# A change to a kernel

A Trainium2 kernel in Tile. Each change is traced through the code before it is run; then its result is given, and at the end why.

## The inputs

From the reference program:

~~~python
D_MODEL = 2048
BATCH = 1
SEQ = 256
DEPTH = 2
N_HEADS = 16
HEAD_DIM = D_MODEL // N_HEADS
D_FF = 4 * D_MODEL
N_META = 16
BLOCK = 128
N_A_LAYERS = DEPTH // 2
N_B_LAYERS = DEPTH - N_A_LAYERS
RMS_EPS = 1e-6
FGATE_BIAS_LO = 1.0
FGATE_BIAS_HI = 6.0
kernel_name = "yoco_fox_stickbreak_hybrid"
_drawn_inputs = setup_inputs
def setup_inputs(seed: int = 0) -> dict:
    key = jax.random.key(seed)
    ks = jax.random.split(key, 16)
    f32 = jnp.float32
    d_in_scale = D_MODEL ** -0.5
    x = jax.random.normal(ks[0], (BATCH, SEQ, D_MODEL), f32)
    meta_tokens = jax.random.normal(ks[1], (N_META, D_MODEL), f32)
    norm_attn = 1.0 + 0.02 * jax.random.normal(ks[2], (DEPTH, D_MODEL), f32)
    norm_mlp = 1.0 + 0.02 * jax.random.normal(ks[3], (DEPTH, D_MODEL), f32)
    w_up = jax.random.normal(ks[4], (DEPTH, D_MODEL, D_FF), f32) * d_in_scale
    w_down = jax.random.normal(ks[5], (DEPTH, D_FF, D_MODEL), f32) * (D_FF ** -0.5)
    fox_w_in = jax.random.normal(ks[6], (N_A_LAYERS, D_MODEL, 3 * D_MODEL + N_HEADS), f32) * d_in_scale
    fox_b_f = (jnp.linspace(FGATE_BIAS_LO, FGATE_BIAS_HI, N_HEADS, dtype=f32)[None, :]
               + 0.1 * jax.random.normal(ks[7], (N_A_LAYERS, N_HEADS), f32))
    fox_w_o = jax.random.normal(ks[8], (N_A_LAYERS, D_MODEL, D_MODEL), f32) * d_in_scale
    kv_norm = 1.0 + 0.02 * jax.random.normal(ks[9], (D_MODEL,), f32)
    w_kv = jax.random.normal(ks[10], (D_MODEL, 2 * D_MODEL), f32) * d_in_scale
    sb_w_q = jax.random.normal(ks[11], (N_B_LAYERS, D_MODEL, D_MODEL), f32) * d_in_scale
    sb_w_o = jax.random.normal(ks[12], (N_B_LAYERS, D_MODEL, D_MODEL), f32) * d_in_scale
    final_norm = 1.0 + 0.02 * jax.random.normal(ks[13], (D_MODEL,), f32)
    return {"x": x, "meta_tokens": meta_tokens, "norm_attn": norm_attn, "norm_mlp": norm_mlp,
            "w_up": w_up, "w_down": w_down, "fox_w_in": fox_w_in, "fox_b_f": fox_b_f,
            "fox_w_o": fox_w_o, "kv_norm": kv_norm, "w_kv": w_kv, "sb_w_q": sb_w_q,
            "sb_w_o": sb_w_o, "final_norm": final_norm}
def setup_inputs(seed=0):
    import zlib
    import numpy as np
    out = dict(_drawn_inputs(seed))
    spreads = {}
    factors = {'norm_attn': 4.969, 'kv_norm': 6.2, 'final_norm': 7.708, 'norm_mlp': 3.262}
    for name, (base, spread) in spreads.items():
        noise = np.random.default_rng([zlib.crc32(name.encode()), seed]).standard_normal(out[name].shape)
        drawn = base * np.exp(spread * noise) if base else spread * noise
        out[name] = __import__('jax').numpy.asarray(drawn.astype(out[name].dtype))
    for name, factor in factors.items():
        out[name] = (out[name] * factor).astype(out[name].dtype)
    return out
~~~

## The kernel

This version passes the check below.

~~~python
import math
from contextlib import ExitStack
import concourse.bass as bass
import concourse.tile as tile
from concourse import mybir
from concourse._compat import with_exitstack
from concourse.masks import make_identity
F32 = mybir.dt.float32
F32R = mybir.dt.float32r
AF = mybir.ActivationFunctionType
ALU = mybir.AluOpType
AX = mybir.AxisListType
P = 128
D = 2048
NC = D // P
M = 16
S = 256
T = M + S
EPS = 1e-6
BIG = 1.0e30
QSCALE = 1.0 / math.sqrt(P)
N_FF = 4
ROWS = {0: (48, 368), M: (0, 320)}
SPAN = 6
XROW = 640
G_M0, G_KV, G_A1, G_M1, G_FIN = range(5)
G_A0 = None
@with_exitstack
def yoco_kernel(ctx: ExitStack, tc: tile.TileContext, hT_in, gains, b_f, w_f, w_qkv0, w_o0, w_up, w_dn,
                w_kv, w_q1, w_o1, outT):
    nc = tc.nc
    const = ctx.enter_context(tc.tile_pool(name="const", bufs=1))
    wraw = ctx.enter_context(tc.tile_pool(name="wraw", bufs=4))
    align = ctx.enter_context(tc.tile_pool(name="align", bufs=1))
    wspl = ctx.enter_context(tc.tile_pool(name="wspl", bufs=4))
    xs = ctx.enter_context(tc.tile_pool(name="xs", bufs=2))
    tmp = ctx.enter_context(tc.tile_pool(name="tmp", bufs=2))
    att = ctx.enter_context(tc.tile_pool(name="att", bufs=2))
    pacc = ctx.enter_context(tc.tile_pool(name="pacc", bufs=4, space=bass.MemoryType.PSUM))
    patt = ctx.enter_context(tc.tile_pool(name="patt", bufs=4, space=bass.MemoryType.PSUM))
    nc.scalar.preload_act_table_set("natural_log_exp_and_others")
    rows = const.tile([P, (1 + T) * NC], F32, name="rows")
    g_a0 = rows[:, :NC]
    hT = rows[:, NC:].rearrange("p (c t) -> p c t", c=NC)
    g_sb = const.tile([P, 5, NC], F32, name="g_sb")
    bf_sb = const.tile([NC, 1], F32, name="bf_sb")
    mean_w = const.tile([P, P], F32, name="mean_w")
    nc.vector.memset(mean_w, 1.0 / D)
    mean_r = const.tile([P, P], F32R, name="mean_r")
    nc.vector.tensor_copy(mean_r, mean_w)
    idle = patt.tile([P, 512], F32, tag="patt", name="idle")
    for _ in range(9):
        nc.tensor.matmul(idle[:, :P], mean_w, mean_w, start=True, stop=True)
    ident = const.tile([P, P], F32, name="ident")
    make_identity(nc, ident)
    maskA = const.tile([P, 416], F32, name="maskA")
    nc.gpsimd.memset(maskA, 0.0)
    nc.gpsimd.affine_select(out=maskA[:, 0:144], in_=maskA[:, 0:144], compare_op=ALU.is_ge, fill=BIG,
                            base=M, pattern=[[-1, 144]], channel_multiplier=1)
    nc.gpsimd.affine_select(out=maskA[:, 144:416], in_=maskA[:, 144:416], compare_op=ALU.is_ge, fill=BIG,
                            base=M + P, pattern=[[-1, T]], channel_multiplier=1)
    maskM = const.tile([P, 4, 32], F32, name="maskM")
    nc.gpsimd.memset(maskM, 0.0)
    nc.gpsimd.affine_select(out=maskM, in_=maskM, compare_op=ALU.is_ge, fill=BIG, base=0,
                            pattern=[[-32, 4], [-1, 32]], channel_multiplier=1)
    nc.gpsimd.affine_select(out=maskM, in_=maskM, compare_op=ALU.is_ge, fill=BIG, base=31,
                            pattern=[[32, 4], [0, 32]], channel_multiplier=-1)
    maskB = const.tile([P, 416], F32, name="maskB")
    nc.gpsimd.memset(maskB, 0.0)
    nc.gpsimd.affine_select(out=maskB[:, 0:144], in_=maskB[:, 0:144], compare_op=ALU.is_gt, fill=-BIG,
                            base=M, pattern=[[-1, 144]], channel_multiplier=1)
    nc.gpsimd.affine_select(out=maskB[:, 144:416], in_=maskB[:, 144:416], compare_op=ALU.is_gt, fill=-BIG,
                            base=M + P, pattern=[[-1, T]], channel_multiplier=1)
    maskD = const.tile([P, 8, M], F32, name="maskD")
    nc.gpsimd.memset(maskD, 1.0)
    nc.gpsimd.affine_select(out=maskD, in_=maskD, compare_op=ALU.is_ge, fill=0.0, base=0,
                            pattern=[[-M, 8], [0, M]], channel_multiplier=1)
    nc.gpsimd.affine_select(out=maskD, in_=maskD, compare_op=ALU.is_ge, fill=0.0, base=M - 1,
                            pattern=[[M, 8], [0, M]], channel_multiplier=-1)
    pad = align.tile([P, 16], F32, name="pad")
    nc.gpsimd.memset(pad, 0.0)
    class Split:
        def __init__(self, label, t0):
            n = T - t0
            self.t0 = t0
            rows = xs.tile([P, NC * XROW + 64], F32R, tag="x", name=f"x_{label}")
            hi, lo = ROWS[t0]
            o = min(hi, lo)
            rows = rows[:, o:o + NC * XROW].rearrange("p (c t) -> p c t", c=NC)
            self.hi, self.lo = (rows[:, :, k - o:k - o + n] for k in (hi, lo))
            if t0:
                self.wide = {}
                for name, k in (("hi", hi), ("lo", lo)):
                    nc.gpsimd.tensor_copy(rows[:, 0, k - o + n:k - o + n + SPAN], pad[:, :SPAN])
                    self.wide[name] = rows[:, 0, k - o:k - o + n + SPAN]
    def split_chunk(sp, gi, c):
        g = g_a0[:, c:c + 1] if gi is None else g_sb[:, gi, c:c + 1]
        if sp is xa and c == 0:
            nc.vector.tensor_scalar(sp.hi[:, c], hT[:, c, sp.t0:], g, None, op0=ALU.mult)
        else:
            nc.scalar.activation(sp.hi[:, c], hT[:, c, sp.t0:], AF.Copy, scale=g)
        nc.vector.scalar_tensor_tensor(out=sp.lo[:, c], in0=hT[:, c, sp.t0:], scalar=g,
                                       in1=sp.hi[:, c].bitcast(F32), op0=ALU.mult, op1=ALU.subtract)
    class Norm:
        def __init__(self, label, t0):
            self.label, self.t0 = label, t0
            self.acc = tmp.tile([P, T], F32, tag="ssq", bufs=1, name=f"ssq_{label}")
        def add(self, c):
            t0 = self.t0
            if c == 0:
                nc.scalar.activation(self.acc[:, t0:], hT[:, c, t0:], AF.Square)
                return
            sq = tmp.tile([P, T], F32, tag="sq", name=f"sq_{self.label}_{c}")
            nc.scalar.activation(sq[:, t0:], hT[:, c, t0:], AF.Square)
            nc.vector.tensor_tensor(out=self.acc[:, t0:], in0=self.acc[:, t0:], in1=sq[:, t0:], op=ALU.add)
        def finish(self):
            n = T - self.t0
            ps = patt.tile([P, 512], F32, tag="patt", name=f"pms_{self.label}")
            hi, lo = (tmp.tile([P, T], F32R, tag="sq", name=f"ss{x}_{self.label}")[:, :n] for x in ("h", "l"))
            nc.scalar.activation(hi, self.acc[:, self.t0:], AF.Copy)
            nc.vector.tensor_tensor(out=lo, in0=self.acc[:, self.t0:], in1=hi.bitcast(F32), op=ALU.subtract)
            nc.tensor.matmul(ps[:, :n], mean_r, hi, start=True, stop=False)
            nc.tensor.matmul(ps[:, :n], mean_r, lo, start=False, stop=True)
            a = tmp.tile([P, T], F32, tag="sq", name=f"rs_a_{self.label}")
            y = tmp.tile([P, T], F32, tag="rs_y", bufs=1, name=f"rs_y_{self.label}")
            t = tmp.tile([P, T], F32, tag="sq", name=f"rs_t_{self.label}")
            r = tmp.tile([P, T], F32, tag="rstd", name=f"rstd_{self.label}")
            nc.vector.tensor_scalar(a[:, :n], ps[:, :n], EPS, None, op0=ALU.add)
            nc.scalar.activation(y[:, :n], a[:, :n], AF.Ln)
            nc.scalar.activation(y[:, :n], y[:, :n], AF.Exp, scale=-0.5)
            nc.vector.tensor_tensor(out=t[:, :n], in0=y[:, :n], in1=y[:, :n], op=ALU.mult)
            nc.vector.tensor_tensor(out=t[:, :n], in0=t[:, :n], in1=a[:, :n], op=ALU.mult)
            nc.vector.tensor_scalar(t[:, :n], t[:, :n], -0.5, 1.5, op0=ALU.mult, op1=ALU.add)
            nc.vector.tensor_tensor(out=r[:, self.t0:], in0=y[:, :n], in1=t[:, :n], op=ALU.mult)
            return r
    uid = [0]
    queued, pinned = [], [False]
    def gemm_matmul(*args, **kw):
        ins = nc.tensor.matmul(*args, **kw).ins
        if queued and pinned[0]:
            tc.add_manual_dep(ins, queued[0].name, mybir.DependencyInfo(mybir.DependencyClass.NoSync,
                                                                        mybir.DependencyReason.DATA))
        queued[:] = [ins]
    def behind(ins):
        tc.add_manual_dep(ins.ins, queued[0].name, mybir.DependencyInfo(mybir.DependencyClass.NoSync,
                                                                        mybir.DependencyReason.DATA))
    def gemm_group(wblk, sp, t0, evac, before={}, after={}, load_x=None, widen=False, mid={}):
        uid[0] += 1
        u = uid[0]
        accs = [pacc.tile([P, 512], F32, tag="acc", name=f"acc_{u}_{m}") for m in range(4)]
        n = T - t0
        for kb in range(4):
            src_w = wblk[kb].rearrange("p (k c) -> p k c", k=4)
            if kb in before:
                before[kb]()
            piece = 1 if load_x is not None and kb < 2 else 2
            raws = [wraw.tile([P, 2, 512], F32, tag="raw", name=f"raw_{u}_{kb}_{hf}") for hf in range(2)]
            for k0 in range(0, 4, piece):
                if load_x is not None:
                    load_x(range(4 * kb + k0, 4 * kb + k0 + piece))
                if load_x is not None and kb == k0 == 0:
                    for c0 in (0, 256):
                        nc.scalar.dma_start(raws[0][:, 0, c0:c0 + 256], src_w[:, 0, c0:c0 + 256])
                else:
                    nc.sync.dma_start(raws[k0 // 2][:, k0 % 2:k0 % 2 + piece], src_w[:, k0:k0 + piece])
            parts = []
            for hf in range(2):
                whi = wspl.tile([P, 2 * 576], F32R, tag="whi", name=f"whi_{u}_{kb}_{hf}")
                wlo = wspl.tile([P, 2, 576], F32R, tag="wlo", name=f"wlo_{u}_{kb}_{hf}")
                if t0:
                    whi = whi.rearrange("p (k c) -> p k c", k=2)[:, :, 16:528]
                    wlo = wlo[:, :, 16:528]
                else:
                    whi = whi[:, :1024].rearrange("p (k c) -> p k c", k=2)
                    wlo = wlo[:, :, :512]
                boxes = [(o, piece, 0, 512) for o in range(0, 2, piece)]
                if load_x is not None and kb == hf == 0:
                    boxes = [(o, 1, c0, c0 + 256) for o in range(2) for c0 in (0, 256)]
                for o, no, c0, c1 in boxes:
                    if load_x is not None and kb == c0 == 0:
                        if hf == o == 0:
                            split_chunk(xa, G_A0, 0)
                        else:
                            with tc.issue_after(on_act.ins), tc.issue_after(on_dve.ins):
                                split_chunk(xa, G_A0, 2 * hf + o)
                    src = raws[hf][:, o:o + no, c0:c1]
                    hp, lp = whi[:, o:o + no, c0:c1], wlo[:, o:o + no, c0:c1]
                    on_act = nc.scalar.activation(hp, src, AF.Copy)
                    on_dve = nc.vector.tensor_tensor(out=lp, in0=src, in1=hp.bitcast(F32), op=ALU.subtract)
                parts.append((whi, wlo))
            if kb in after:
                with tc.issue_after(on_act.ins), tc.issue_after(on_dve.ins):
                    after[kb]()
            if load_x is not None and kb == 0:
                runs = [([0], range(2)), ([0], range(2, 4))] + [([kc], range(4)) for kc in range(1, 4)]
            elif kb in (0, 3):
                runs = [(range(4), [m]) for m in range(4)]
            else:
                runs = [(range(2 * hf, 2 * hf + 2), range(4)) for hf in range(2)]
            pinned[0] = load_x is None
            for part, (kcs, ms) in enumerate(runs):
                if part == 1 and kb in mid:
                    mid[kb]()
                if load_x is not None:
                    pinned[0] = kb == 0 and part < 2
                if t0 or pinned[0] and load_x is not None:
                    series = [(w, x, kc, m) for w, x in ((0, "hi"), (0, "lo"), (1, "hi")) for m in ms for kc in kcs]
                else:
                    series = [(w, x, kc, m) for m in ms for kc in kcs for w, x in ((0, "hi"), (0, "lo"), (1, "hi"))]
                for i, (w, x, kc, m) in enumerate(series):
                    over = SPAN if widen and kb == m == 0 and i in (0, 4, 8) else 0
                    rhs = sp.wide[x] if over else getattr(sp, x)[:, 4 * kb + kc]
                    gemm_matmul(accs[m][:, :n + over], parts[kc // 2][w][:, kc % 2, m * P:(m + 1) * P], rhs,
                                start=kb == kc == w == 0 and x == "hi", stop=kb == kc == 3 and w == 1)
                if kb == 3:
                    for m in ms:
                        evac(m, accs[m][:, :n])
    def residual_add(c, acc, t0):
        nc.vector.tensor_tensor(out=hT[:, c, t0:], in0=acc, in1=hT[:, c, t0:], op=ALU.add)
    norm = Norm("a0", 0)
    xa = Split("a0", 0)
    box = {}
    def load_x(chunks):
        c0, n = chunks[0], len(chunks)
        first, end = (NC + c * T if c else 0 for c in (c0, c0 + n))
        nc.sync.dma_start(rows[:, first:end], hT_in[:, first:end])
        for c in chunks:
            if c >= 4:
                split_chunk(xa, G_A0, c)
    def first_norm(kb):
        if kb == 1:
            box["wf"] = load_gates()
        for c in range(4 * kb, 4 * kb + 4):
            norm.add(c)
    fq_sb = const.tile([P, 2, NC], F32, name="fq_sb")
    fqm_sb = const.tile([P, 4], F32, name="fqm_sb")
    f_dram = tc.dram_tile([NC, T], F32, name="f_dram")
    def load_gates():
        nc.scalar.dma_start(bf_sb, b_f)
        nc.scalar.dma_start(g_sb, gains)
        wf_sb = att.tile([P, NC, NC], F32, tag="qs", name="wf_sb")
        wf = att.tile([P, NC, 2 * NC], F32, tag="qs", name="wf")
        nc.scalar.dma_start(wf_sb, w_f)
        nc.vector.memset(wf, 0.0)
        nc.vector.tensor_tensor(out=wf[:, :, :NC], in0=wf_sb, op=ALU.mult,
                                in1=g_a0.unsqueeze(2).to_broadcast([P, NC, NC]))
        both = att.tile([P, P], F32, tag="pk", bufs=3, name="both")[:, :NC]
        nc.vector.tensor_reduce(out=both, in_=ident.rearrange("p (b h) -> p h b", h=2 * NC)[:, :NC], op=ALU.add, axis=AX.X)
        return wf, both
    def gate_products():
        wf, _ = box["wf"]
        pf = box["pf"] = patt.tile([P, 512], F32, tag="patt", name="pf")
        for k in range(NC):
            i = 32 * (k % 4)
            nc.tensor.matmul(pf[i:i + 32, :T], wf[:, k, :], hT[:, k], start=k < 4, stop=k >= NC - 4)
    def forget_gates(parts):
        pf = patt.tile([P, 512], F32, tag="patt", name="pf_sum")
        nc.tensor.matmul(pf[:NC, :T], box["wf"][1], parts, start=True, stop=True)
        fx = tmp.tile([P, T], F32, tag="relu", name="fx")[:NC]
        fe = tmp.tile([P, T], F32, tag="u2", name="fe")[:NC]
        fc = tmp.tile([P, T], F32, tag="relu", name="fc")[:NC]
        nc.vector.tensor_scalar(fx, pf[:NC, :T], bf_sb, None, op0=ALU.add)
        nc.scalar.activation(fe, fx, AF.Abs)
        nc.scalar.activation(fe, fe, AF.Exp, scale=-1.0)
        nc.scalar.activation(fe, fe, AF.Ln, bias=1.0)
        nc.vector.scalar_tensor_tensor(out=fx, in0=fx, scalar=0.0, in1=fe, op0=ALU.min, op1=ALU.subtract)
        nc.vector.memset(fe, 0.0)
        nc.vector.tensor_tensor_scan(out=fc, data0=fx, data1=fe, initial=0.0, op0=ALU.add, op1=ALU.add)
        pf = patt.tile([P, 512], F32, tag="patt", name="pfq")
        for b in range(2):
            nc.tensor.transpose(pf[:, b * NC:(b + 1) * NC], fc[:, M + b * P:M + (b + 1) * P], ident[:NC, :NC])
        nc.vector.tensor_copy(fq_sb, pf[:, :2 * NC].rearrange("p (b h) -> p b h", b=2))
        nc.scalar.dma_start(f_dram, fc)
    def meta_gates():
        for g in range(4):
            nc.scalar.dma_start(fqm_sb[:, g:g + 1], f_dram[4 * g:4 * g + 4, :32].rearrange("h (t o) -> h t o", o=1))
    def split_q(q, label):
        parts = [att.tile([P, 4, P], F32R, tag="qs", name=f"q{x}_{label}") for x in ("h", "l")]
        nc.scalar.activation(parts[0], q, AF.Copy)
        nc.vector.tensor_tensor(out=parts[1], in0=q, in1=parts[0].bitcast(F32), op=ALU.subtract)
        return parts
    def keys(label):
        kT = att.tile([P, 4, T], F32, tag="kT", bufs=1, name=f"kT{label}")
        kh, kl = (att.tile([P, 4, T], F32R, tag="kv", name=f"k{x}{label}") for x in ("h", "l"))
        def evac(m, acc):
            nc.vector.tensor_tensor(out=kT[:, m, :], in0=acc, in1=box["rstd"], op=ALU.mult)
            nc.scalar.activation(kh[:, m, :], kT[:, m, :], AF.Copy)
            box["kl"] = nc.vector.tensor_tensor(out=kl[:, m, :], in0=kT[:, m, :], in1=kh[:, m, :].bitcast(F32),
                                                op=ALU.subtract)
        return kT, (kh, kl), evac
    def scores(q, qs, kT, ks, j, label):
        ps = patt.tile([P, 512], F32, tag="patt", name=f"ps_{label}_{j}")
        nc.tensor.matmul(ps[:, :144], q[:, j, :], kT[:, j, :144], start=True, stop=True)
        for i, (a, b) in enumerate(((0, 0), (0, 1), (1, 0))):
            nc.tensor.matmul(ps[:, 144:416], qs[a][:, j, :], ks[b][:, j, :], start=i == 0, stop=i == 2)
        return ps
    def turned(s, label):
        sb, pt = (att.tile([P, 4, 416], F32, tag="s", bufs=3, name=f"{t}_{label}").rearrange("p h k -> p (h k)")[:, :1536]
                  for t in ("sb", "pt"))
        src, out = (t.rearrange("p (u k) -> p u k", k=P) for t in (sb, pt))
        def piece(first, last):
            if first == 0:
                for o, u, n in ((0, 0, P), (144, P, 2 * P)):
                    nc.vector.transpose(out=sb.rearrange("p (h k) -> p h k", h=4)[:, :, u:u + n], in_=s[:, :, o:o + n])
            for i in range(first, last):
                a, b = 32 * (i // 4), 32 * (i % 4)
                nc.scalar.activation(out[b:b + 32, :, a:a + 32], src[a:a + 32, :, b:b + 32], AF.Copy)
        pt = pt.rearrange("p (h k) -> p h k", h=4)
        probs = [pt]
        def divide():
            hi, lo = (att.tile([P, 4, 416], F32R, tag="s", bufs=3, name=f"p{t}_{label}")[:, :, :2 * P] for t in ("h", "l"))
            nc.scalar.activation(hi, pt[:, :, :2 * P], AF.Copy)
            nc.vector.tensor_tensor(out=lo, in0=pt[:, :, :2 * P], in1=hi.bitcast(F32), op=ALU.subtract)
            probs.extend((hi, lo))
        return probs, piece, divide
    def values(label):
        vT = att.tile([P, 4, T], F32, tag="kv", name=f"vT{label}")
        return vT, lambda m, acc: nc.vector.tensor_tensor(out=vT[:, m, :], in0=acc, in1=box["rstd"], op=ALU.mult)
    def token_major(vT, label):
        vt = att.tile([P, 4, T], F32, tag="kv", name=f"vt_{label}")[:, :, :2 * P]
        out, src = (t.rearrange("p h (b t) -> p h b t", t=P) for t in (vt, vT[:, :, :2 * P]))
        def piece(first, last):
            for i in range(first, last):
                a, b = 32 * (i // 4), 32 * (i % 4)
                nc.vector.transpose(out=out[b:b + 32, :, :, a:a + 32], in_=src[a:a + 32, :, :, b:b + 32])
        vals = [out]
        def divide():
            vs = att.tile([P, 4, T], F32R, tag="kv", name=f"vs_{label}")
            hi, lo = (vs[:, :, t:t + P] for t in (0, P))
            nc.scalar.activation(hi, out[:, :, 0, :], AF.Copy)
            nc.vector.tensor_tensor(out=lo, in0=out[:, :, 0, :], in1=hi.bitcast(F32), op=ALU.subtract)
            vals.extend((hi, lo))
        return vals, piece, divide
    def early(turn_p, plan):
        return {kb: (lambda a=a, b=b: turn_p(a, b)) for kb, (a, b) in plan.items()}
    def turns(turn_p, turn_v, p, v, divided=True):
        def piece(kb):
            for (turn, divide), plan in ((turn_p, p), (turn_v, v)):
                if kb in plan:
                    turn(*plan[kb])
                if divided and kb == max(plan):
                    divide()
        return {kb: (lambda kb=kb: piece(kb)) for kb in range(4)}
    PLANS = {0: ({2: (0, 4), 3: (4, 8)}, {0: (8, 12), 1: (12, 16)}, {0: (0, 4), 1: (4, 10), 2: (10, 16)}),
             2: ({3: (0, 4)}, {0: (4, 8), 1: (8, 12), 2: (12, 16)}, {1: (0, 5), 2: (5, 10), 3: (10, 16)}),
             1: ({3: (0, 4)}, {0: (4, 8), 1: (8, 12), 2: (12, 16)}, {0: (0, 2), 1: (2, 9), 2: (9, 16)})}
    def corner_probs(packed, label):
        pm = tmp.tile([P, 32], F32, tag="corner", bufs=1, name=f"pm_{label}")
        for b in range(0, P, 32):
            nc.vector.transpose(out=pm[b:b + 32, :], in_=packed[P - 32:P, b:b + 32])
        pm_sb = tmp.tile([P, T], F32, tag="u2", name=f"pm_sb_{label}")[:, :2 * P]
        nc.vector.tensor_tensor(out=pm_sb[:, :P].rearrange("p (b q) -> p b q", q=M), in1=maskD, op=ALU.mult,
                                in0=pm[:, 32 - M:].unsqueeze(1).to_broadcast([P, 8, M]))
        return pm_sb
    def outputs(g, ao, p, v, pm_sb, vm_sb, label):
        pc = patt.tile([P, 512], F32, tag="patt", name=f"pc_{label}")
        behind(nc.tensor.matmul(pc[:, :P], vm_sb, pm_sb, start=True, stop=True))
        nc.scalar.copy(pm_sb, pc[:, :P])
        for pr in range(2):
            po = patt.tile([P, 2, 256], F32, tag="patt", name=f"po_{label}_{pr}")
            for i in range(2):
                j = 2 * pr + i
                wide = [(v[1][:, j], p[1][:, j]), (v[1][:, j], p[2][:, j]), (v[2][:, j], p[1][:, j])] if len(v) == 3 else [
                    (v[0][:, j, 0, :], p[0][:, j, :2 * P])]
                for k, (vk, pk) in enumerate(wide):
                    ins = nc.tensor.matmul(po[:, i, :], vk, pk, start=i == k == 0, stop=False)
                    if i == k == 0:
                        behind(ins)
                nc.tensor.matmul(po[:, i, P:], v[0][:, j, 1, :], p[0][:, j, 2 * P:], start=False, stop=i == 1)
            last = po.rearrange("p i (c q) -> p (i c) q", c=2)[:, :, P - M:]
            nc.vector.tensor_tensor(out=last, in0=last, op=ALU.add,
                                    in1=pm_sb[:, 64 * pr:64 * pr + 64].rearrange("p (s q) -> p s q", q=M))
            put_split(ao, 4 * g + 2 * pr, 2, M, S, po)
    def packed(src, label):
        n = src.shape[2]
        t = att.tile([P, P], F32, tag="pk", bufs=3, name=f"pk_{label}")[:, :4 * n]
        nc.gpsimd.tensor_copy(t.rearrange("p (h t) -> p h t", h=4), src)
        return t
    def corners(a, b, label):
        t = att.tile([P, P], F32, tag="pk", bufs=3, name=f"pk_{label}")
        for i, src in enumerate((a, b)):
            nc.gpsimd.tensor_copy(t.rearrange("p (h c t) -> p h c t", h=4, c=2)[:, :, i, :], src)
        return t
    def turned_corners(parts, out, label):
        n = len(parts)
        ct = tmp.tile([P, T], F32, tag="u2", name=f"ct_{label}")[:, :n * P].rearrange("p (s k) -> p s k", s=n)
        for i, src in enumerate(parts):
            nc.vector.transpose(out=ct[:, i], in_=src)
        out = out.rearrange("p (s k) -> p s k", s=n)
        for a in range(0, P, 32):
            for b in range(0, P, 32):
                copy = nc.scalar.copy if n == 2 and a < 64 else nc.gpsimd.tensor_copy
                copy(out[b:b + 32, :, a:a + 32], ct[a:a + 32, :, b:b + 32])
    def last_keys(vT):
        return vT[:, :, M:].rearrange("p h (c t) -> p h c t", c=2)[:, :, :, P - M:]
    def put_split(sp, h, nh, t, n, src):
        hi, lo = (x[:, h:h + nh, t - sp.t0:t - sp.t0 + n] for x in (sp.hi, sp.lo))
        nc.scalar.activation(hi, src, AF.Copy)
        nc.vector.tensor_tensor(out=lo, in0=src, in1=hi.bitcast(F32), op=ALU.subtract)
    ao = Split("o0", 0)
    late, turning = [], {}
    for g in range(4):
        qT = att.tile([P, 4, T], F32, tag="qT", bufs=4, name=f"qT0_{g}")
        def evac_q(m, acc, qT=qT):
            nc.vector.scalar_tensor_tensor(out=qT[:, m, :], in0=acc, scalar=-QSCALE, in1=box["rstd"],
                                           op0=ALU.mult, op1=ALU.mult)
        if g == 0:
            gemm_group(w_qkv0[0], xa, 0, lambda m, acc, qT=qT: nc.scalar.copy(qT[:, m, :], acc),
                       after={kb: (lambda kb=kb: first_norm(kb)) for kb in range(4)}, load_x=load_x)
            gate_products()
            box["rstd"] = norm.finish()
            parts = tmp.tile([P, T], F32, tag="relu", name="parts")
            nc.vector.tensor_tensor(out=parts, in0=box["pf"][:, :T], in1=box["rstd"], op=ALU.mult)
            for m in range(4):
                evac_q(m, qT[:, m, :])
            forget_gates(parts)
        else:
            gemm_group(w_qkv0[3 * g], xa, 0, evac_q, {2: late[0]}, turning)
        qs = split_q(qT[:, :, M + P:], f"0_{g}")
        for f in late[1:]:
            f()
        fk = att.tile([P, 4, T], F32, tag="qT", bufs=4, name=f"fk_{g}")
        nc.scalar.dma_start(fk, f_dram[4 * g:4 * g + 4, :].unsqueeze(0).to_broadcast([P, 4, T]))
        if g == 0:
            meta_gates()
        s = att.tile([P, 4, 416], F32, tag="s", bufs=3, name=f"s_{g}")
        def decays(j):
            for i, (o, n) in enumerate(((0, 144), (144, T))):
                box["s"] = nc.vector.scalar_tensor_tensor(out=s[:, j, o:o + n], in0=fk[:, j, :n],
                                                          scalar=fq_sb[:, i, 4 * g + j:4 * g + j + 1],
                                                          in1=maskA[:, o:o + n], op0=ALU.subtract, op1=ALU.add)
        kT, ks, evac_k = keys(f"0_{g}")
        gemm_group(w_qkv0[3 * g + 1], xa, 0, evac_k,
                   after={j: (lambda j=j: decays(j)) for j in range(4)} if g else {})
        if g == 0:
            for j in range(4):
                with tc.issue_after(box["kl"].ins):
                    decays(j)
        for j in range(4):
            h = 4 * g + j
            ps = scores(qT[:, :, M:M + P], qs, kT, ks, j, f"0_{g}")
            st = att.tile([P, 4], F32, tag="st", name=f"st_{h}")
            for i, (o, n) in enumerate(((0, 144), (144, T))):
                nc.vector.tensor_tensor_reduce(out=s[:, j, o:o + n], in0=ps[:, o:o + n], in1=s[:, j, o:o + n],
                                               scale=1.0, scalar=3.0e38, op0=ALU.add, op1=ALU.min,
                                               accum_out=st[:, i:i + 1])
                nc.scalar.activation(s[:, j, o:o + n], s[:, j, o:o + n], AF.Exp, bias=st[:, i:i + 1], scale=-1.0,
                                     accum_out=st[:, 2 + i:3 + i])
            nc.vector.reciprocal(st[:, 2:4], st[:, 2:4])
            for i, (o, n) in enumerate(((0, 144), (144, T))):
                nc.vector.tensor_scalar(s[:, j, o:o + n], s[:, j, o:o + n], st[:, 2 + i:3 + i], None, op0=ALU.mult)
        qm = packed(qT[:, :, :32], f"qm_{g}")
        s0 = tmp.tile([P, T], F32, tag="sq", name=f"s0_{g}")[:, :P]
        def meta(g=g, qm=qm, kT=kT, s0=s0, fk=fk, last=box["s"]):
            ps = patt.tile([P, 512], F32, tag="patt", name=f"ps0_{g}")
            behind(nc.tensor.matmul(ps[:, :P], qm, kT[:, :, :32], start=True, stop=True))
            st = att.tile([P, 4], F32, tag="st", name=f"st0_{g}")
            with tc.issue_after(last.ins):
                nc.vector.scalar_tensor_tensor(out=s0.rearrange("p (h k) -> p h k", h=4), in0=fk[:, :, :32],
                                               scalar=fqm_sb[:, g:g + 1], in1=maskM, op0=ALU.subtract, op1=ALU.add)
            nc.vector.tensor_tensor_reduce(out=s0, in0=ps[:, :P], in1=s0, scale=1.0,
                                           scalar=3.0e38, op0=ALU.add, op1=ALU.min, accum_out=st[:, 0:1])
            nc.scalar.activation(s0, s0, AF.Exp, bias=st[:, 0:1], scale=-1.0, accum_out=st[:, 1:2])
            nc.vector.reciprocal(st[:, 1:2], st[:, 1:2])
            nc.vector.tensor_scalar(s0, s0, st[:, 1:2], None, op0=ALU.mult)
        sm = corners(s[:, :, P:144], s[:, :, 400:416], f"sm_0_{g}")
        probs, *turn_p = turned(s, f"0_{g}")
        vT, evac_v = values(f"0_{g}")
        plan = PLANS[0 if g else 2]
        gemm_group(w_qkv0[3 * g + 2], xa, 0, evac_v, {2: meta}, early(turn_p[0], plan[0]))
        vals, *turn_v = token_major(vT, f"0_{g}")
        vm_sb = tmp.tile([P, T], F32, tag="relu", name=f"vm_sb_{g}")[:, :2 * P]
        turned_corners([vT[:, :, 0:32], last_keys(vT)], vm_sb, f"0_{g}")
        def small(g=g, vm_sb=vm_sb, sm=sm, s0=s0, box=box):
            box["pm"] = pm_sb = corner_probs(sm, f"0_{g}")
            nc.vector.transpose(out=pm_sb[:, P:], in_=s0)
            po = patt.tile([P, 512], F32, tag="patt", name=f"pom_{g}")
            behind(nc.tensor.matmul(po[:, :P], vm_sb[:, :P], pm_sb[:, P:], start=True, stop=True))
            put_split(ao, 4 * g, 4, 0, M, po[:, :P].rearrange("p (h q) -> p h q", h=4)[:, :, :M])
        turning = turns(turn_p, turn_v, *plan[1:])
        late = [small, lambda g=g, probs=probs, vals=vals, vm_sb=vm_sb, box=box:
                outputs(g, ao, probs, vals, box["pm"][:, :P], vm_sb[:, P:], f"0_{g}")]
    def out_proj(w, ao, t0, gi, label, late, turning):
        norm = Norm(label, t0)
        xm = Split(label, t0)
        for g in range(4):
            def evac(m, acc, g=g):
                c = 4 * g + m
                residual_add(c, acc, t0)
                split_chunk(xm, gi, c)
                norm.add(c)
            gemm_group(w[g], ao, t0, evac, {2: late[0]} if g == 0 else {},
                       turning if g == 0 else {}, widen=t0 == M, mid={2: late[1]} if g == 0 else {})
        return xm, norm
    def mlp(layer, xm, norm, t0, last_evac):
        box = {}
        def get_rstd():
            box["r"] = norm.finish()
        for f in range(N_FF):
            u = Split(f"u{layer}_{f}", t0)
            for g in range(4):
                def evac(m, acc, g=g):
                    c = 4 * g + m
                    r = tmp.tile([P, T], F32, tag="relu", name=f"relu_{layer}_{f}_{c}")
                    u2 = tmp.tile([P, T], F32, tag="u2", name=f"u2_{layer}_{f}_{c}")
                    nc.vector.scalar_tensor_tensor(out=r[:, t0:], in0=acc, scalar=0.0, in1=box["r"][:, t0:],
                                                   op0=ALU.max, op1=ALU.mult)
                    nc.scalar.activation(u2[:, t0:], r[:, t0:], AF.Square)
                    nc.scalar.activation(u.hi[:, c], u2[:, t0:], AF.Copy)
                    nc.vector.tensor_tensor(out=u.lo[:, c], in0=u2[:, t0:], in1=u.hi[:, c].bitcast(F32),
                                            op=ALU.subtract)
                gemm_group(w_up[layer, f, g], xm, t0, evac, {2: get_rstd} if f == g == 0 else {},
                           widen=t0 == M and g % 2 == 1)
            for g in range(4):
                def evac(m, acc, g=g):
                    if layer and f == N_FF - 1 and g == m == 3:
                        last_chunk(acc)
                        return
                    residual_add(4 * g + m, acc, t0)
                    if f == N_FF - 1:
                        last_evac(4 * g + m)
                gemm_group(w_dn[layer, f, g], u, t0, evac, widen=t0 == M and g % 2 == 1)
    xm, norm_m = out_proj(w_o0, ao, 0, G_M0, "m0", late, turning)
    norm1 = Norm("a1", 0)
    def after_layer0(c):
        if c == 0:
            box["xq"] = Split("a1", M)
        split_chunk(box["xq"], G_A1, c)
        norm1.add(c)
    mlp(0, xm, norm_m, 0, after_layer0)
    xq = box["xq"]
    xc = Split("kv", 0)
    def get_rstd1():
        box["rstd"] = norm1.finish()
    qT1 = [att.tile([P, 4, T], F32, tag="qT", bufs=4, name=f"qT1_{g}") for g in range(4)]
    for g in range(4):
        def evac_q1(m, acc, g=g):
            q = qT1[g][:, m, :S]
            nc.vector.scalar_tensor_tensor(out=q, in0=acc, scalar=QSCALE, in1=box["rstd"][:, M:],
                                           op0=ALU.mult, op1=ALU.mult)
        def split_c(kb, g=g):
            for c in ([4 * kb + g - 1] if g < 3 else [4 * kb + 2, 4 * kb + 3]):
                split_chunk(xc, G_KV, c)
        gemm_group(w_q1[g], xq, M, evac_q1, {2: get_rstd1} if g == 0 else {},
                   after={kb: (lambda kb=kb: split_c(kb)) for kb in range(4)} if g else {}, widen=g > 0)
    ao = Split("o1", M)
    late, turning = [], {}
    for g in range(4):
        kT, ks, evac_k = keys(f"1_{g}")
        gemm_group(w_kv[2 * g], xc, 0, evac_k, {1: late[0], 3: late[1]} if late else {}, turning)
        q = qT1[g]
        qs = split_q(q[:, :, P:S], f"1_{g}")
        s, e, r = (att.tile([P, 4, 416], F32, tag="s", bufs=3, name=f"{t}1_{g}") for t in ("s", "e", "r"))
        for pr in range(2):
            two = slice(2 * pr, 2 * pr + 2)
            for j in range(2 * pr, 2 * pr + 2):
                ps = scores(q[:, :, :P], qs, kT, ks, j, f"1_{g}")
                nc.vector.tensor_tensor(out=s[:, j, :], in0=ps[:, :416], in1=maskB, op=ALU.add)
            nc.scalar.activation(e[:, two], s[:, two], AF.Abs)
            nc.scalar.activation(e[:, two], e[:, two], AF.Exp, scale=-1.0)
            nc.scalar.activation(e[:, two], e[:, two], AF.Ln, bias=1.0)
            nc.scalar.activation(r[:, two], s[:, two], AF.Relu)
            for j in range(2 * pr, 2 * pr + 2):
                for o, n in ((0, 144), (144, T)):
                    back = slice(o + n - 1, o - 1 if o else None, -1)
                    nc.vector.tensor_tensor_scan(out=r[:, j, back], data0=r[:, j, back], data1=e[:, j, back],
                                                 initial=0.0, op0=ALU.add, op1=ALU.add)
            nc.vector.tensor_tensor(out=r[:, two], in0=s[:, two], in1=r[:, two], op=ALU.subtract)
            nc.scalar.activation(r[:, two], r[:, two], AF.Exp)
        sm = corners(r[:, :, P:144], r[:, :, 400:416], f"sm_1_{g}")
        probs, *turn_p = turned(r, f"1_{g}")
        vT, evac_v = values(f"1_{g}")
        gemm_group(w_kv[2 * g + 1], xc, 0, evac_v, after=early(turn_p[0], PLANS[1][0]))
        vc = corners(vT[:, :, P:144], vT[:, :, 256:T], f"vc1_{g}") if g == 3 else None
        vals, *turn_v = token_major(vT, f"1_{g}")
        vm_sb = tmp.tile([P, T], F32, tag="relu", name=f"vm1_sb_{g}")[:, :P]
        if g < 3:
            turned_corners([last_keys(vT)], vm_sb, f"1_{g}")
        def small(g=g, vc=vc, vm_sb=vm_sb, sm=sm, box=box):
            box["pm"] = corner_probs(sm, f"1_{g}")
            if g < 3:
                return
            pv = patt.tile([P, 512], F32, tag="patt", name=f"pvc_{g}")
            behind(nc.tensor.transpose(pv[:, :P], vc, ident))
            nc.scalar.copy(vm_sb, pv[:, :P])
        turning = turns(turn_p, turn_v, *PLANS[1][1:], divided=g < 3)
        late = [small, lambda g=g, probs=probs, vals=vals, vm_sb=vm_sb, box=box:
                outputs(g, ao, probs, vals, box["pm"][:, :P], vm_sb, f"1_{g}")]
    xm, norm_m = out_proj(w_o1, ao, M, G_M1, "m1", late, turning)
    pms = patt.tile([P, 512], F32, tag="patt", name="pms_fin")
    box = {}
    def add_squares(src, first):
        for b in range(2):
            ins = nc.tensor.matmul(pms[:, b:b + 1], src[:, M + b * P:M + (b + 1) * P], mean_w[:, 0:1],
                                   start=first and b == 0, stop=False)
            behind(ins)
            queued[:] = [ins.ins]
    normf = Norm("fin", M)
    def last_evac(c):
        if c < NC - 2:
            normf.add(c)
        else:
            sq = box["sq"] = tmp.tile([P, T], F32, tag="sq", name=f"sq_fin_{c}")
            nc.scalar.activation(sq[:, M:], hT[:, c, M:], AF.Square)
        nc.scalar.activation(hT[:, c, M:], hT[:, c, M:], AF.Copy, scale=g_sb[:, G_FIN, c:c + 1])
    eps = tmp.tile([P, 1], F32, tag="eps", bufs=1, name="eps")
    nc.vector.memset(eps, EPS)
    def last_chunk(acc):
        c = NC - 1
        add_squares(normf.acc, True)
        add_squares(box["sq"], False)
        sq = tmp.tile([P, T], F32, tag="sq", name=f"sq_fin_{c}")
        for b in range(2):
            t = slice(M + b * P, M + (b + 1) * P)
            nc.vector.tensor_tensor(out=hT[:, c, t], in0=acc[:, b * P:(b + 1) * P], in1=hT[:, c, t], op=ALU.add)
            nc.scalar.activation(sq[:, t], hT[:, c, t], AF.Square)
            queued[:] = [nc.tensor.matmul(pms[:, b:b + 1], sq[:, t], mean_w[:, 0:1], start=False, stop=b == 1).ins]
        nc.scalar.activation(hT[:, c, M:], hT[:, c, M:], AF.Copy, scale=g_sb[:, G_FIN, c:c + 1])
    mlp(1, xm, norm_m, M, last_evac)
    fin = tmp.tile([P, 16, 2], F32, tag="fin", bufs=1, name="fin")
    y, t, rs = (fin[:, i, :] for i in range(3))
    nc.scalar.activation(y, pms[:, :2], AF.Ln, bias=eps)
    nc.scalar.activation(y, y, AF.Exp, scale=-0.5)
    nc.vector.scalar_tensor_tensor(out=t, in0=pms[:, :2], scalar=EPS, in1=y, op0=ALU.add, op1=ALU.mult)
    nc.vector.scalar_tensor_tensor(out=t, in0=t, scalar=-0.5, in1=y, op0=ALU.mult, op1=ALU.mult)
    nc.vector.scalar_tensor_tensor(out=rs, in0=t, scalar=1.5, in1=y, op0=ALU.add, op1=ALU.mult)
    warm = patt.tile([P, 512], F32, tag="patt", name="warm")
    for _ in range(4):
        behind(nc.tensor.matmul(warm[:, :P], mean_w, mean_w, start=True, stop=True))
    prs = []
    for i in range(2):
        pr = patt.tile([P, 512], F32, tag="patt", name=f"pr_fin_{i}")
        for b in range(2):
            nc.tensor.matmul(pr[:, b * P:(b + 1) * P], rs[:, b:b + 1].to_broadcast([P, P]), ident,
                             start=True, stop=True)
        prs.append(pr[:, :S])
    ob = xs.tile([P, NC * XROW + 64], F32, tag="x", name="ob")[:, :NC * S].rearrange("p (c t) -> p c t", c=NC)
    pr_sb = tmp.tile([P, T], F32, tag="relu", name="pr_sb")[:, :S]
    nc.scalar.copy(pr_sb, prs[1])
    for c, n in [(0, 1), (1, 1), (2, 2), (4, 2), (6, 2), (12, 2), (14, 2)]:
        nc.vector.tensor_tensor(out=ob[:, c:c + n, :S], in0=hT[:, c:c + n, M:], op=ALU.mult,
                                in1=prs[0].unsqueeze(1).to_broadcast([P, n, S]))
        nc.sync.dma_start(outT[:, c:c + n, :], ob[:, c:c + n, :S])
    for c in (8, 10):
        nc.gpsimd.tensor_tensor(out=ob[:, c:c + 2, :S], in0=hT[:, c:c + 2, M:], op=ALU.mult,
                                in1=pr_sb.unsqueeze(1).to_broadcast([P, 2, S]))
        nc.scalar.dma_start(outT[:, c:c + 2, :], ob[:, c:c + 2, :S])
def _blocks(w):
    import numpy as np
    n = w.shape[1] // 512
    b = w.reshape(4, 4, P, n, 512).transpose(3, 0, 2, 1, 4)
    return np.ascontiguousarray(b).reshape(n, 4, P, 2048)
def _feature_major(a):
    return a.T.reshape(NC, P, a.shape[0]).transpose(1, 0, 2)
def kernel(x, meta_tokens, norm_attn, norm_mlp, w_up, w_down, fox_w_in, fox_b_f, fox_w_o, kv_norm, w_kv,
           sb_w_q, sb_w_o, final_norm):
    import numpy as np
    import concourse.bacc as bacc
    from concourse.bass_utils import run_bass_kernel_spmd
    f = np.asarray
    x, meta_tokens, norm_attn, norm_mlp = f(x), f(meta_tokens), f(norm_attn), f(norm_mlp)
    w_up, w_down, fox_w_in, w_kv = f(w_up), f(w_down), f(fox_w_in), f(w_kv)
    gains = np.stack([norm_attn[0], norm_mlp[0], f(kv_norm), norm_attn[1], norm_mlp[1], f(final_norm)])
    qkv = _blocks(fox_w_in[0][:, :3 * D]).reshape(3, 4, 4, P, 2048)
    kv = _blocks(w_kv).reshape(2, 4, 4, P, 2048)
    arrays = {
        "gains": gains[1:].reshape(5, NC, P).transpose(2, 0, 1),
        "hT_in": np.concatenate([gains[0].reshape(NC, P).T,
                                 _feature_major(np.concatenate([meta_tokens, x[0]], axis=0)).reshape(P, NC * T)], axis=1),
        "b_f": f(fox_b_f).reshape(NC, 1),
        "w_f": fox_w_in[0][:, 3 * D:].reshape(NC, P, NC).transpose(1, 0, 2),
        "w_qkv0": qkv.transpose(1, 0, 2, 3, 4).reshape(12, 4, P, 2048),
        "w_o0": _blocks(f(fox_w_o)[0]),
        "w_up": np.stack([_blocks(w).reshape(4, 4, 4, P, 2048) for w in w_up]),
        "w_dn": np.stack([[_blocks(w[i * D:(i + 1) * D]) for i in range(N_FF)] for w in w_down]),
        "w_kv": kv.transpose(1, 0, 2, 3, 4).reshape(8, 4, P, 2048),
        "w_q1": _blocks(f(sb_w_q)[0]),
        "w_o1": _blocks(f(sb_w_o)[0]),
    }
    arrays = {k: np.ascontiguousarray(arrays[k]) for k in ("hT_in", "gains", *(k for k in arrays if k not in ("hT_in", "gains")))}
    nc = bacc.Bacc("TRN2", target_bir_lowering=False, num_devices=1, dynamic_dma_scratch_size=1024)
    args = [nc.dram_tensor(k, v.shape, mybir.dt.from_np(v.dtype), kind="ExternalInput").ap()
            for k, v in arrays.items()]
    out = nc.dram_tensor("outT", (P, NC, S), F32, kind="ExternalOutput").ap()
    with tile.TileContext(nc, schedule_with_timeline_sim=True) as tc:
        yoco_kernel(tc, *args, out)
    r = run_bass_kernel_spmd(nc, [arrays], core_ids=[0])
    got = r.results[0]["outT"]
    return np.ascontiguousarray(got.transpose(2, 1, 0).reshape(1, S, D))
~~~

## The check

Each version is built for the chip and then run in the instruction-level simulator with its race detector on. The run must end, and the outputs must be finite and agree with the reference within bounds. A version can fail by a data race, a semaphore race, a deadlock, NaN or inf, wrong values, a read of memory that it has not written, or a refusal by the build. The simulator fills memory that was never written with NaN and refuses most reads of bytes that still belong to an earlier tile. Tile gives a tile its slot at its first write; tiles of one tag take their slots in the order in which the code first writes them, while other ready work may be reordered; a deadlock over slots is found when the kernel is built.

## Change 1, to the kernel above

~~~diff
--- before.py
+++ after.py
@@ -236,11 +236,12 @@
     fqm_sb = const.tile([P, 4], F32, name="fqm_sb")
     f_dram = tc.dram_tile([NC, T], F32, name="f_dram")
     def load_gates():
-        nc.scalar.dma_start(bf_sb, b_f)
-        nc.scalar.dma_start(g_sb, gains)
         wf_sb = att.tile([P, NC, NC], F32, tag="qs", name="wf_sb")
         wf = att.tile([P, NC, 2 * NC], F32, tag="qs", name="wf")
-        nc.scalar.dma_start(wf_sb, w_f)
+        nc.gpsimd.tensor_copy(wf_sb[:, 0, :1], hT[:, 13, :1])
+        nc.gpsimd.dma_start(wf_sb, w_f)
+        nc.gpsimd.dma_start(bf_sb, b_f)
+        nc.gpsimd.dma_start(g_sb, gains)
         nc.vector.memset(wf, 0.0)
         nc.vector.tensor_tensor(out=wf[:, :, :NC], in0=wf_sb, op=ALU.mult,
                                 in1=g_a0.unsqueeze(2).to_broadcast([P, NC, NC]))
@@ -252,7 +253,9 @@
         pf = box["pf"] = patt.tile([P, 512], F32, tag="patt", name="pf")
         for k in range(NC):
             i = 32 * (k % 4)
-            nc.tensor.matmul(pf[i:i + 32, :T], wf[:, k, :], hT[:, k], start=k < 4, stop=k >= NC - 4)
+            ins = nc.tensor.matmul(pf[i:i + 32, :T], wf[:, k, :], hT[:, k], start=k < 4, stop=k >= NC - 4)
+            behind(ins)
+            queued[:] = [ins.ins]
     def forget_gates(parts):
         pf = patt.tile([P, 512], F32, tag="patt", name="pf_sum")
         nc.tensor.matmul(pf[:NC, :T], box["wf"][1], parts, start=True, stop=True)
@@ -468,11 +471,21 @@
         vT, evac_v = values(f"0_{g}")
         plan = PLANS[0 if g else 2]
         gemm_group(w_qkv0[3 * g + 2], xa, 0, evac_v, {2: meta}, early(turn_p[0], plan[0]))
+        if g == 3:
+            vm, vc = packed(vT[:, :, 0:32], f"vm_{g}"), corners(vT[:, :, P:144], vT[:, :, 256:T], f"vc_{g}")
         vals, *turn_v = token_major(vT, f"0_{g}")
         vm_sb = tmp.tile([P, T], F32, tag="relu", name=f"vm_sb_{g}")[:, :2 * P]
-        turned_corners([vT[:, :, 0:32], last_keys(vT)], vm_sb, f"0_{g}")
-        def small(g=g, vm_sb=vm_sb, sm=sm, s0=s0, box=box):
+        if g < 3:
+            turned_corners([vT[:, :, 0:32], last_keys(vT)], vm_sb, f"0_{g}")
+        def small(g=g, corner=(vm, vc) if g == 3 else None, vm_sb=vm_sb, sm=sm, s0=s0, box=box):
             box["pm"] = pm_sb = corner_probs(sm, f"0_{g}")
+            if corner:
+                pv = patt.tile([P, 512], F32, tag="patt", name=f"pvm_{g}")
+                for i, src in enumerate(corner):
+                    ins = nc.tensor.transpose(pv[:, i * P:(i + 1) * P], src, ident)
+                    if i == 0:
+                        behind(ins)
+                nc.scalar.copy(vm_sb, pv[:, :2 * P])
             nc.vector.transpose(out=pm_sb[:, P:], in_=s0)
             po = patt.tile([P, 512], F32, tag="patt", name=f"pom_{g}")
             behind(nc.tensor.matmul(po[:, :P], vm_sb[:, :P], pm_sb[:, P:], start=True, stop=True))
@@ -489,7 +502,7 @@
                 residual_add(c, acc, t0)
                 split_chunk(xm, gi, c)
                 norm.add(c)
-            gemm_group(w[g], ao, t0, evac, {2: late[0]} if g == 0 else {},
+            gemm_group(w[g], ao, t0, evac, {1: late[0]} if g == 0 else {},
                        turning if g == 0 else {}, widen=t0 == M, mid={2: late[1]} if g == 0 else {})
         return xm, norm
     def mlp(layer, xm, norm, t0, last_evac):
~~~

### Trace

1. Hunks in the diff's order.
 - `load_gates`: the three loads move from the scalar queue to gpsimd. A new `nc.gpsimd.tensor_copy(wf_sb[:, 0, :1], hT[:, 13, :1])` comes before the `w_f` load. It touches `wf_sb` (tag "qs"), `bf_sb`, `g_sb` and column 0 of chunk 13 in `rows`.
 - `gate_products`: 16 matmuls into `pf` get ordering edges through `behind` and `queued`.
 - Layer-0 V, g == 3: `packed` and `corners` make `vm` and `vc` (tag "pk", bufs=3). `turned_corners` runs only for g < 3.
 - `small`: for g == 3, two PE transposes into a `patt` bank, then a scalar copy into `vm_sb` (tag "relu").
 - `out_proj`: `late[0]` moves from kb 2 to kb 1, for both layers.

2. Who writes `hT[:, 13, :1]` before the new copy reads it? `hT` is a view of `rows` with no other backing. The first writer of chunk c is `nc.sync.dma_start(rows[:, first:end], hT_in[:, first:end])` inside `load_x`. `load_x` is called in `gemm_group` as `load_x(range(4 * kb + k0, 4 * kb + k0 + piece))`, with `piece` 1 for kb < 2 and 2 otherwise.
 - kb=0: chunks 0, 1, 2, 3, one each. The chunk-0 transfer covers `rows[:, 0:304]`, gains included.
 - kb=1: chunks 4, 5, 6, 7, so the last column written is 16 + 8·288 = 2320.
 - kb=2: chunks 8–9 and 10–11.
 - kb=3: chunks 12–13 and 14–15.
 The caller of `load_gates` is `first_norm`, under `if kb == 1:`. It is reached through `after[kb]()` once kb=1's loads and splits have been traced, and before the loop goes to kb=2.

3. The read column is 16 + 13·288 = 3760, beyond 2320. In code order the copy therefore comes before the transfer of chunks 12–13, which covers 3472 to 4048. Does any earlier instruction fill that column? There is no memset of `rows`, and `hT` is otherwise written only by `residual_add` and the final scaling, much later.

4. Can the scheduler put the load first? Dependencies are tracked from the access history in code order. A read followed by a write to the same bytes becomes write-after-read, so the chunk 12–13 transfer must wait for the gpsimd copy. The opposite order is ruled out, because the edge points from the copy to the transfer. The copy therefore reads bytes of a `const` tile that nothing has filled, and the simulator holds NaN there.

5. Does the later overwrite rescue it? `nc.gpsimd.dma_start(wf_sb, w_f)` covers all of `[P, NC, NC]`, including `[:, 0, :1]`, and write-after-write orders it behind the copy. The value would not reach `wf`. The read itself still takes place, and the check lists a read of unwritten memory as a failure. The finding is an unwritten read on every schedule.

6. Other aspects of the gate loads. Is the DMA legal from gpsimd? Source and destination are both F32 and plain, and the Trainium skill allows plain copies on the software path. Descriptors go to a ring in SBUF; each load has at most 128 short rows. `dynamic_dma_scratch_size=1024` is given, and the Trainium skill does not say how that number divides into descriptors, so capacity stays open without evidence of overflow. `bf_sb` is first read in `forget_gates` and `g_sb` in `out_proj`, both after their loads in code.

7. `gate_products`: do the added edges close a cycle? It runs after `gemm_group` returns, so `queued` holds the last gemm matmul. k=0 goes behind that, k=1 behind k=0, and so on to k=15. All edges point backwards in code on one engine. Each quadrant i = 0, 32, 64, 96 starts once at k = 0..3 and stops at k = 12..15. By the skill's PSUM page, groups in different quadrants of one bank are independent, so the start flags clear nothing that is still needed.

8. "pk" slots at g == 3: qm, sm, vm, vc make four tiles over three slots. Who holds on? `qm` is last read by the matmul in `meta`, traced at kb 2 of the V gemm, before `vm` is first written. `sm`, `vm` and `vc` then live until `small` in `out_proj`. Three live tiles fit three slots. The next "pk" user is `sm_1_0`, in layer 1. No slot cycle appears.

9. Do the shapes match the replaced path? `packed(vT[:, :, 0:32])` gives 4·32 = 128 columns. `corners` gives h, c, t = 4·2·16 = 128, with tokens 128–143 and 256–271, the same as `last_keys`. Transposes write F32 into 256 columns of one 512-column bank. The second start flag clears bits, not data, and nothing accumulates there. The scalar copy moves 256 columns into `vm_sb`, which is `[:, :2 * P]`. `corner=(vm, vc) if g == 3 else None` does not evaluate the names for g < 3.

10. `vm_sb_3` is now first written inside `small`. Between its `tile()` call and that write no other "relu" tile is written: `out_proj` up to kb 1 uses none, and the MLP comes later. Slot order holds.

11. `late[0]` at kb 1: does `box["pm"]` exist before `outputs`? `mid={2: late[1]}` runs later at kb 2, so yes. `put_split(ao, 12, 4, 0, M, ...)` fills chunks 12–15, which are read at kb 3. `queued` is non-empty from kb 0. In layer 1, `small` at g == 3 transposes `vc`, made before; `sm` is complete as well. This closes.

12. Weighing: steps 7 to 11 close, and step 6 leaves only ring capacity unsettled. Steps 2 to 5 give a read of `rows` column 3760 before its only loader, on every schedule, early in the run. The forecast is a failure by a read of memory never written. Less likely is the same NaN reported as a non-finite value on the way, and a pass would need the overwritten read to go unnoticed.

Verdict before the run: it reads memory that it has not written, or goes out of bounds (chance of passing: 12 in 100).

### Result

The version read memory that it had not written, or went out of bounds.

~~~text
RuntimeError: Attempt to read data for sbuf tensor rows_83 (id: 6) accessed memory that's uninitialized
~~~

## Trying a fix

Steps 2 to 5 found it: the message's `rows_83` is the `rows` tile, whose column 3760 the gpsimd copy reads. The repair can trace the copy after chunk 13's load; calling `load_gates` at kb 3 does so and keeps chunk 13 as the trigger. No other printed read slips likewise.

~~~diff
--- before.py
+++ after.py
@@ -229,5 +229,5 @@
                 split_chunk(xa, G_A0, c)
     def first_norm(kb):
-        if kb == 1:
+        if kb == 3:
             box["wf"] = load_gates()
         for c in range(4 * kb, 4 * kb + 4):
~~~

At kb 3, `load_x` has already traced chunks 12 and 13 when `after[3]` runs, so the copy becomes a true read-after-write. `box["wf"]` is still set before `gate_products`, and neither tag "qs" nor "pk" has an earlier user. The new risk is a later `wf` holding the chained gate matmuls, but nothing it needs waits on them. The gpsimd descriptor space and the new corner transposes remain untested, a modest weight against passing. Chance of passing: 88 in 100.

The patched version passed the check.

The run confirms the patch; no chip was used. It cures the fault: the copy now reads loaded bytes. It gives up tracing the gate loads beside kb 1. Only the `w_f` load has a data edge to the copy; `bf_sb` and `g_sb` have none, so a trigger for all three needs a copy into each, or some other edge such as a manual dependency. The cause's "column 3760" is false: `T` is 272, so the column is 3552. The run tested no other hunk alone.

## Why change 1 failed

The deciding rule is that Tile draws its dependencies from the accesses in code order: a read traced before its load makes the load wait for the read, whatever the schedule. Before the change these lines were safe. The gate loads read nothing from `rows`, the product took only `g_a0`, which comes with chunk 0, and `norm.add` reads only the chunks of its own kb.

On a chip (not run) the stray value would likely do no harm: `nc.gpsimd.dma_start(wf_sb, w_f)` overwrites all of `wf_sb`, Tile orders it after the copy, and `wf` is computed only from the loaded data. Only the checker objects.

The trace in hindsight. The forecast was right. Steps 2 to 4 decided it: the load order by kb, the read column beyond all that is loaded by then, and the dependency that fixes the copy before the transfer.

The column numbers of steps 2, 3 and 12 are false, because they take 288 columns for a chunk where `T = M + S` is 272. The chunk-0 transfer covers `rows[:, 0:288]`, chunks 0 to 7 end before column 2192, the read column is 16 + 13·272 = 3552, and chunks 12–13 cover `rows[:, 3280:3824]`. The read column still lies beyond the loaded ones, so the conclusion is unchanged.

Step 3 is false in "otherwise written only by `residual_add` and the final scaling": `last_chunk` also adds into `hT` for c = 15 with its own `nc.vector.tensor_tensor`. Nothing there touches column 3552 beforehand, so the finding stands.

Step 6 left the descriptor ring's capacity open. The patched version still issues the three loads from gpsimd, so the check accepts them. It also keeps the changes of steps 7 to 11, which the check therefore accepts too.

To carry over. When a dummy read is added to delay a load, compare the chunk it reads with the chunks whose loads are already issued at that point in code order, since Tile makes a later load wait for the read instead of the reverse.
